# A change to a kernel

A Trainium2 kernel in raw Bass. Each change is traced through the code before it is run; then its result is given, and at the end why.

## The inputs

From the reference program:

~~~python
D_MODEL = 1024
BATCH = 1
SEQ = 512
DEPTH = 2
N_MIXERS = 2
N_POOL_LAYERS = (DEPTH + 1) // 2
N_SGU_LAYERS = DEPTH // 2
POOL_WINDOWS = (2, 4, 8, 16)
POOL_GROUPS = 4
POOL_WIDTH = D_MODEL
POOL_GROUP_DIM = POOL_WIDTH // POOL_GROUPS
SGU_CHUNK = 128
SGU_HEADS = 4
SGU_WIDTH = 2 * D_MODEL
SGU_HEAD_DIM = SGU_WIDTH // SGU_HEADS
N_EXPERTS = 64
TOP_K = 8
N_GROUPS = 8
TOPK_GROUPS = 4
EXPERT_DIM = D_MODEL // 4
SHARED_DIM = EXPERT_DIM
ROUTED_SCALE = 2.5
EXPERT_BLOCK = 128
DEEPNORM_ALPHA = (2 * DEPTH) ** 0.25
DEEPNORM_BETA = (8 * DEPTH) ** -0.25
LN_EPS = 1e-5
kernel_name = "hybrid_pool_sgu_moe_deepnorm"
_drawn_inputs = setup_inputs
def setup_inputs(seed: int = 0) -> dict:
    key = jax.random.key(seed)
    keys = iter(jax.random.split(key, 32))
    def nrm(shape, scale):
        return jax.random.normal(next(keys), shape, jnp.float32) * scale
    beta = DEEPNORM_BETA
    return {
        "x": nrm((BATCH, SEQ, D_MODEL), 1.0),
        "pool_w_in": nrm((N_POOL_LAYERS, D_MODEL, POOL_WIDTH), D_MODEL ** -0.5),
        "pool_w_grp": nrm((N_POOL_LAYERS, POOL_GROUPS, POOL_GROUP_DIM, POOL_GROUP_DIM), POOL_GROUP_DIM ** -0.5),
        "pool_scale": 1.0 + nrm((N_POOL_LAYERS, POOL_WIDTH), 0.1),
        "pool_w_out": nrm((N_POOL_LAYERS, POOL_WIDTH, D_MODEL), beta * POOL_WIDTH ** -0.5),
        "sgu_w_in": nrm((N_SGU_LAYERS, D_MODEL, 2 * SGU_WIDTH), D_MODEL ** -0.5),
        "sgu_b_in": nrm((N_SGU_LAYERS, 2 * SGU_WIDTH), 0.02),
        "sgu_ln_g": 1.0 + nrm((N_SGU_LAYERS, SGU_WIDTH), 0.1),
        "sgu_ln_b": nrm((N_SGU_LAYERS, SGU_WIDTH), 0.02),
        "sgu_w_s": nrm((N_SGU_LAYERS, SGU_HEADS, SGU_CHUNK, SGU_CHUNK), SGU_CHUNK ** -0.5),
        "sgu_b_s": 1.0 + nrm((N_SGU_LAYERS, SGU_HEADS, SGU_CHUNK), 0.1),
        "sgu_w_out": nrm((N_SGU_LAYERS, SGU_WIDTH, D_MODEL), beta * SGU_WIDTH ** -0.5),
        "ln_mix_g": 1.0 + nrm((DEPTH, D_MODEL), 0.1),
        "ln_mix_b": nrm((DEPTH, D_MODEL), 0.02),
        "moe_w_router": nrm((DEPTH, D_MODEL, N_EXPERTS), D_MODEL ** -0.5),
        "moe_router_bias": nrm((DEPTH, N_EXPERTS), 0.01),
        "moe_w_gate": nrm((DEPTH, N_EXPERTS, D_MODEL, EXPERT_DIM), D_MODEL ** -0.5),
        "moe_w_up": nrm((DEPTH, N_EXPERTS, D_MODEL, EXPERT_DIM), D_MODEL ** -0.5),
        "moe_w_down": nrm((DEPTH, N_EXPERTS, EXPERT_DIM, D_MODEL), beta * EXPERT_DIM ** -0.5),
        "moe_sh_gate": nrm((DEPTH, D_MODEL, SHARED_DIM), D_MODEL ** -0.5),
        "moe_sh_up": nrm((DEPTH, D_MODEL, SHARED_DIM), D_MODEL ** -0.5),
        "moe_sh_down": nrm((DEPTH, SHARED_DIM, D_MODEL), beta * SHARED_DIM ** -0.5),
        "ln_ffn_g": 1.0 + nrm((DEPTH, D_MODEL), 0.1),
        "ln_ffn_b": nrm((DEPTH, D_MODEL), 0.02),
    }
def setup_inputs(seed=0):
    import zlib
    import numpy as np
    out = dict(_drawn_inputs(seed))
    spreads = {}
    factors = {'sgu_b_in': 3.479, 'sgu_ln_b': 4.292}
    for name, (base, spread) in spreads.items():
        noise = np.random.default_rng([zlib.crc32(name.encode()), seed]).standard_normal(out[name].shape)
        drawn = base * np.exp(spread * noise) if base else spread * noise
        out[name] = __import__('jax').numpy.asarray(drawn.astype(out[name].dtype))
    for name, factor in factors.items():
        out[name] = (out[name] * factor).astype(out[name].dtype)
    return out
~~~

## The kernel

This version passes the check below. Parts that the changes do not touch are left out, as marked.

~~~python
from contextlib import ExitStack
import concourse.bass as bass
from concourse import mybir
ALU = mybir.AluOpType
# ... lines 5 to 10 stand in the diff
BANK = 512
CAP = 112
RING = 12
AHEAD = 5
ROWS = 4
WAYS = 4
# ... lines 17 to 26 left out
def hybrid_trunk(nc, x, pool_w_in, pool_w_grp, pool_scale, pool_w_out, sgu_w_in, sgu_b_in, sgu_ln_g, sgu_ln_b,
                 sgu_w_s, sgu_b_s, sgu_w_out, ln_mix_g, ln_mix_b, moe_w_router, moe_router_bias, moe_w_gate,
                 moe_w_up, moe_w_down, moe_sh_gate, moe_sh_up, moe_sh_down, ln_ffn_g, ln_ffn_b, out):
    _, S, D = x.shape
    DEPTH, E, _, F = moe_w_gate.shape
    T = S // P
    K = D // P
    J = F // P
# ... lines 35 to 38 left out
    SW = sgu_w_in.shape[2] // 2
    KS = SW // P
    HEADS = sgu_w_s.shape[1]
    ALPHA = (2 * DEPTH) ** 0.25
    HALF = D // 2
# ... lines 44 to 53 stand in the diff
        def sb(name, shape, dt=F32):
            return ctx.enter_context(nc.sbuf_tensor(name, shape, dt))
# ... lines 56 to 63 stand in the diff
        ones = sb("ones", [P, P])
# ... lines 65 to 69 left out
        scale_col = sb("scale_col", [P, K])
# ... lines 71 to 75 left out
        mv = sb("mv", [P, T, 2])
        std = sb("std", [P, T])
        rstd = sb("rstd", [P, T])
# ... lines 79 to 84 stand in the diff
            for d in dims:
                n *= d
            assert at + n <= WORK
            v = work[:, at:at + n]
            if len(dims) == 2:
                v = v.rearrange("p (a b) -> p a b", a=dims[0])
            if len(dims) == 3:
                v = v.rearrange("p (a b c) -> p a b c", a=dims[0], b=dims[1])
            return v, at + n
        gain_shift, end = area(0, 2, D)
        ZP = 16 + S
        z_pad, at = area(end, 2, ZP)
# ... lines 97 to 103 stand in the diff
        v_bias, at = area(at, 2, 256)
        wsT, at = area(at, HEADS, P)
        ws_sum, at = area(at, HEADS, P)
        bs_row, at = area(at, HEADS, P)
        ws_raw, _ = area(T * SW, HEADS, P)
        xg, at = area(end, WAYS, D)
        xgT, at = area(at, 2, K, CAP)
        sil, at = area(at, 2, J * CAP)
        hT, at = area(at, 2, J, CAP)
        y_at = at
        y_sb, at = area(at, WAYS, D)
        onehot, at = area(at, 2, T, CAP)
        slot_no, at = area(at, CAP)
        table, at = area(at, T, E * 3)
        posm, at = area(at, T, E)
        sh_sil, at = area(at, J, S)
        sh_hT, at = area(at, J, S)
        slots, at = area(at, E * 3)
# ... lines 122 to 139 left out
        gsum, r_at = area(r_at, T)
# ... lines 141 to 146 stand in the diff
        small = sem("small")
        rows_used = sem("rows_used")
        x_in = sem("x_in")
        gain_in = sem("gain_in")
        dve_step = sem("dve_step")
# ... lines 152 to 158 stand in the diff
        u_ps, u_sb, sp_ps, gated_ok = map(sem, ("u_ps", "u_sb", "sp_ps", "gated_ok"))
        names = ("mix_ps mix_res "
                 "x1_stored table_ok shg_ps sh_sil_ok sh_h_ok shy_ps base_ok "
                 "o_w o_onehot o_idx_ps o_idx o_gath o_gathered o_t o_xgt_a o_xgt_b o_h o_silu o_hok o_y o_ya o_yb o_scat o_scattered o_done").split()
        L = [{n: sem(f"{n}_{l}") for n in names} for l in range(DEPTH)]
        onehot_ok, idx_ps, idx_ok, t_ps, xgt_a, xgt_b, h_ps, silu_ok, h_ok, y_ps, ya, yb = map(
            sem, ("onehot_ok", "idx_ps", "idx_ok", "t_ps", "xgt_a", "xgt_b", "h_ps", "silu_ok", "h_ok", "y_ps", "ya", "yb"))
        gathered = [sem(f"gathered{i}") for i in range(WAYS)]
        scattered = [sem(f"scattered{i}") for i in range(WAYS)]
        rows_in = [sem(f"rows_in{i}") for i in range(ROWS)]
        logit_ps, score_ok, chosen_ok, pos_ps, slots_ok, zeroed = map(
# ... lines 170 to 180 stand in the diff
            return count(i, r, WAYS, 16) + 16 + l * 16 * (E // WAYS)
        def wait_scattered(eng, l):
            for b in range(WAYS):
                eng.wait_ge(scattered[b], 16 * (E // WAYS) * (l + 1))
        def gate_up_view(place):
            return ring[:, place, :].rearrange("p (c f) -> p c f", c=K)
        def down_view(place):
            return ring[:, place, :].rearrange("p (j d) -> p j d", j=J)
# ... lines 189 to 196 stand in the diff
                        yield "w", pool_w_in[0][:, u * 256:(u + 1) * 256].rearrange("(p c) f -> p c f", c=K)
                    yield "w", pool_w_grp[0].rearrange("g (k p) d -> p (g k) d", p=P)
                    for u in range(4):
                        yield "r", pool_w_out[0][u * 256:(u + 1) * 256, :].rearrange("(k p) d -> p k d", p=P)
                else:
                    for u in list(range(8, 16)) + list(range(8)):
# ... lines 203 to 230 stand in the diff
                sp.dma_start(ring[:, place, :], src).then_inc(landed[place], 16)
            def load_gate_up(l, i, r):
                wait(sp, h_ps, nth(l, i, r) - WAYS + 1)
                load(l, i, r, 0, moe_w_gate)
                load(l, i, r, 1, moe_w_up)
            def load_down(l, i, r):
                wait(sp, y_ps, nth(l, i, r) - WAYS + 1)
                load(l, i, r, 2, moe_w_down)
            def load_rows(l):
                wait_scattered(sp, l)
                sp.wait_ge(L[l]["o_done"], 1)
                picks = picked_dram[l].rearrange("(t p k) d -> t p (k d)", t=T, k=TOP)
                for n in range(T * TOP // 2):
                    g = l * T * TOP // 2 + n
                    wait(sp, rows_used, (g - ROWS + 1 if n >= ROWS else 0))
# ... lines 246 to 268 stand in the diff
                    i = body * WAYS
# ... lines 270 to 300 left out
        def _(pool):
# ... lines 302 to 348 left out
            for l in range(DEPTH):
# ... lines 350 to 352 left out
                else:
# ... lines 354 to 357 left out
                    for u in range(8):
# ... lines 359 to 362 left out
                        if u == 1:
# ... lines 364 to 370 stand in the diff
                    pool.dma_start(x1_dram[l][t * P:(t + 1) * P, :], x_tok[:, t, :]).then_inc(s["x1_stored"], 16)
# ... lines 372 to 426 left out
        def _(act):
            sc = nc.scalar
            chain = [0]
            def link(ins):
                chain[0] += 1
                ins.then_inc(act_step, 1)
                act.wait_ge(act_step, chain[0])
            with nc.allow_non_contiguous_dma(reason="per-channel columns, a few hundred numbers"):
                act.dma_start(scale_col[:, :], pool_scale[0].rearrange("(k p) -> p k", p=P)).then_inc(small, 16)
                act.dma_start(sgu_cols[:, 0, :], sgu_b_in[0, 0:SW].rearrange("(k p) -> p k", p=P)).then_inc(small, 16)
# ... lines 437 to 442 left out
            SMALL_ALL = 16 * (5 + DEPTH)
# ... lines 444 to 451 stand in the diff
                    if q == 0 and t == 0:
                        act.wait_ge(consts, 11)
                    sc.activation(std[:, t:t + 1], mv[:, t, 1:2], ACT.Sqrt, bias=eps[:, 0:1]).then_inc(norm_std, 1)
            def silu(l, i, r):
                g = nth(l, i, r)
                act.wait_ge(h_ps, g + 1)
# ... lines 458 to 465 left out
            def y_half(l, i, r):
                g, b = nth(l, i, r), r % WAYS
                act.wait_ge(y_ps, g + 1)
# ... lines 469 to 471 left out
                sc.activation(y_sb[0:CAP, b, 0:HALF], ps[2][0:CAP, :], ACT.Copy,
# ... lines 473 to 480 stand in the diff
                            act.wait_ge(small, SMALL_ALL)
# ... lines 482 to 496 stand in the diff
                    act.wait_ge(wsum_ps, 1)
                    sc.activation(ws_sum[:, :, :], ps[7][:, :].rearrange("p (h n) -> p h n", h=HEADS), ACT.Copy).then_inc(wsum_ok, 1)
                    for u in range(8):
                        for t in range(T):
# ... lines 501 to 506 stand in the diff
                                act.wait_ge(v_var, t + 1)
                                sc.activation(std[:, t:t + 1], mv[:, t, 1:2], ACT.Sqrt, bias=eps[:, 0:1]).then_inc(v_std, 1)
                        act.wait_ge(u_ps, j + 1)
                        if j == 0:
# ... lines 511 to 516 stand in the diff
                sc.activation(scores.rearrange("p t e -> p (t e)"), ps[6][:, 0:T * E], ACT.Sigmoid).then_inc(score_ok, 1)
                act.wait_ge(s["shg_ps"], 1)
                for j in range(J):
                    sc.activation(sh_sil[:, j, :], ps[j][:, :], ACT.Silu).then_inc(s["sh_sil_ok"], 1)
# ... lines 521 to 539 left out
                with act.If(n_most > CAP):
                    with act.Fori(0, E) as e:
                        n_e = act.value_load(counts_i[0:1, bass.ds(e, 1)], min_val=0, max_val=S)
                        with act.If(n_e > CAP):
                            for p in range(PASSES - 1):
# ... lines 545 to 552 left out
                                sc.activation(y_sb[0:CAP, 0, 0:HALF], ps[2][0:CAP, :], ACT.Copy,
                                              scale=slots[0:CAP, bass.ds(e * 3 + 2, 1)]).then_inc(s["o_ya"], 1)
# ... lines 555 to 559 left out
                            act.sem_inc(s["o_ya"], PASSES - 1)
# ... lines 561 to 566 stand in the diff
            ve = nc.vector
            chain = [0]
            def link(ins):
                chain[0] += 1
                ins.then_inc(dve_step, 1)
# ... lines 572 to 580 stand in the diff
                ve.bn_aggr(mv[:, t, :], stats[:, t, 0:2, :].rearrange("p a b -> p (a b)")).then_inc(norm_var, 1)
            def norm_apply(q, t):
# ... lines 583 to 593 stand in the diff
                ve.tensor_tensor(onehot[:, r % 2, :, :], slot_no.unsqueeze(1).to_broadcast([P, T, CAP]),
# ... lines 595 to 670 left out
            def place_tokens(l):
                s = L[l]
                dve.wait_ge(pos_ps, l + 1)
                flat = posm.rearrange("p t e -> p (t e)")
# ... lines 675 to 682 left out
            for g, w in enumerate(WINDOWS):
                m = ve.tensor_scalar(edge[:, g, :], edge[:, g, :], 1.0 / w, float(w), ALU.max, ALU.mult)
# ... lines 685 to 692 stand in the diff
                        z = z_pad[:, j % 2, :]
# ... lines 694 to 698 left out
                        link(ve.tensor_tensor(a[:, 16:32], a[:, 16:32], edge[:, g, :], ALU.mult))
                        m = ve.scalar_tensor_tensor(out=pooled[:, j, :], in0=a[:, 16:], scalar=1.0 / WINDOWS[g],
# ... lines 701 to 706 stand in the diff
                        for t in range(T):
# ... lines 708 to 743 stand in the diff
                    norm_stats(2 * l, t)
# ... lines 745 to 790 left out
                with dve.If(n_most > CAP):
                    wait_scattered(dve, l)
                    dve.wait_ge(ya, E * (l + 1))
                    with dve.Fori(0, E) as e:
# ... lines 795 to 824 left out
                            dve.sem_inc(s["o_yb"], PASSES - 1)
# ... lines 826 to 831 stand in the diff
                        n = t * (TOP // 2) + k
# ... lines 833 to 841 left out
        def _(pe):
            te = nc.tensor
            def turn(q):
                for t in range(T):
                    if q > 0:
                        pe.wait_ge(norm_done, (q - 1) * T + t + 1)
                    if t >= 2:
# ... lines 849 to 863 stand in the diff
                wait(pe, idx_ok, g)
# ... lines 865 to 892 left out
            def down(l, i, r):
# ... lines 894 to 904 left out
                m.then_inc(y_ps, 1)
            pe.wait_ge(consts, 11)
            for l in range(DEPTH):
                s = L[l]
                if l == 0:
# ... lines 910 to 918 stand in the diff
                            if 2 * g + jd >= 2:
                                pe.wait_ge(grp_sb, 2 * g + jd - 1)
                            for k in range(2):
                                m = te.matmul(ps[4 + jd][:, :], w[:, g, k, jd * P:(jd + 1) * P], pooled[:, 2 * g + k, :],
                                              start=(k == 0), stop=(k == 1))
# ... lines 924 to 943 stand in the diff
                    for h in range(HEADS):
                        m = te.transpose(ps[6][:, h * P:(h + 1) * P], ws_raw[:, h, :], ident[:, :])
                    m.then_inc(ws_ps, 1)
                    pe.wait_ge(ws_ok, 1)
# ... lines 948 to 960 stand in the diff
# ... lines 961 to 963 left out
                        if j >= 2:
                            pe.wait_ge(gated_ok, j - 1)
                        for t in range(T):
# ... lines 967 to 998 stand in the diff
                    pe.wait_ge(small, 16 * (5 + DEPTH))
                for t in range(T):
                    for c in range(K):
                        m = te.matmul(ps[6][:, t * E:(t + 1) * E], xT[:, c, t * P:(t + 1) * P], wr[:, l, c, :],
                                      start=(c == 0), stop=(c == K - 1))
# ... lines 1004 to 1010 stand in the diff
                                          start=(c == 0), stop=(c == K - 1))
                    m.then_inc(s["shg_ps"], 1)
                pe.wait_ge(score_ok, l + 1)
                pe.wait_ge(chosen_ok, l + 1)
                for t in range(T):
                    for b in range(t + 1):
                        te.matmul(ps[6][:, t * E:(t + 1) * E], before[:, :] if b == t else ones[:, :], chosen[:, b, :],
                                  start=(b == 0), stop=(b == t))
# ... lines 1019 to 1025 stand in the diff
                        n = 2 * t + h
# ... lines 1027 to 1031 left out
                        m.then_inc(s["shy_ps"], 1)
# ... lines 1033 to 1105 left out
def kernel(**inputs):
# ... lines 1107 to 1112 left out
    for name in _INS:
        a = _np.ascontiguousarray(inputs[name])
        arrays[f"in_{name}_dram"] = a
        args.append(nc.dram_tensor(f"in_{name}_dram", a.shape, _mybir.dt.from_np(a.dtype), kind="ExternalInput").ap())
    args.append(nc.dram_tensor("out_0_dram", tuple(inputs["x"].shape), _mybir.dt.float32, kind="ExternalOutput").ap())
# ... lines 1118 to 1120 left out
~~~

## The check

Each version is built for the chip and then run in the instruction-level simulator with its race detector on. The run must end, and the outputs must be finite and agree with the reference within bounds. A version can fail by a data race, a semaphore race, a deadlock, NaN or inf, wrong values, a read of memory that it has not written, or a refusal by the build. The simulator fills memory that was never written with NaN and refuses most reads of bytes that still belong to an earlier tile.

## Change 1, to the kernel above

~~~diff
--- before.py
+++ after.py
@@ -5,6 +5,7 @@
 ACT = mybir.ActivationFunctionType
 AX = mybir.AxisListType
 F32 = mybir.dt.float32
+F32R = mybir.dt.float32r
 U32 = mybir.dt.uint32
 I32 = mybir.dt.int32
 P = 128
@@ -44,10 +45,23 @@
     PASSES = -(-S // CAP)
     assert D == 1024 and S == 512 and F == 256 and E == 64 and SW == 2048 and RING == 3 * WAYS
     UNIT = 2 * D
+    LAG = 4
     LAST_BODY = (E - AHEAD) // WAYS
-    MIX_UNITS = (4 + 1 + 4 + 3, 8 + 8 + 8 + 3)
-    MIX_BASE = (0, MIX_UNITS[0] + 3 * E)
-    MOE_BASE = (MIX_UNITS[0], MIX_BASE[1] + MIX_UNITS[1])
+    RAW = (3, 4, 5, 0, 1, 2)
+    RAW_UNITS = (4 + 1 + 4, 8 + 8 + 8)
+    GROUP_UNIT = 4
+    OUT_UNITS = (4, 8)
+    SPLITS = (8, 24)
+    raw_at, moe_base, loaded = {}, [], [0] * RING
+    for l in range(DEPTH):
+        for m in range(RAW_UNITS[l]):
+            loaded[RAW[m % len(RAW)]] += 1
+            raw_at[l, m] = RAW[m % len(RAW)], 16 * loaded[RAW[m % len(RAW)]]
+        moe_base.append(list(loaded))
+        for u in range(3 * (E + 1)):
+            loaded[u % RING] += 1
+    split_units = [(l, m) for l in range(DEPTH) for m in range(RAW_UNITS[l]) if (l, m) != (0, GROUP_UNIT)]
+    split_no = {unit: n for n, unit in enumerate(split_units)}
     x1_dram = [nc.dram_tensor(f"mixed_rows_{l}", [S, D], F32, kind="Internal").ap() for l in range(DEPTH)]
     picked_dram = [nc.dram_tensor(f"picked_rows_{l}", [S * TOP, D], F32, kind="Internal").ap() for l in range(DEPTH)]
     with ExitStack() as ctx:
@@ -56,8 +70,14 @@
         def sem(name):
             return ctx.enter_context(nc.semaphore(name))
         ps = [ctx.enter_context(nc.psum_tensor(f"ps{i}", [P, BANK], F32)) for i in range(8)]
+        def alias(name, at, shape):
+            return nc.alloc_sbuf_tensor_at(name, shape, F32R, offset=at)
+        def next_place():
+            return -(-nc.sbuf_base // 32) * 32
+        ring_at = next_place()
         ring = sb("ring", [P, RING, UNIT])
         x_tok = sb("x_tok", [P, T, D])
+        xT_at = next_place()
         xT = sb("xT", [P, K, S])
         ident = sb("ident", [P, P])
         before = sb("before", [P, P])
@@ -79,6 +99,7 @@
         counts_i = sb("counts_i", [P, E], I32)
         most_i = sb("most_i", [P, 1], I32)
         WORK = 18432
+        work_at = next_place()
         work = sb("work", [P, WORK])
         def area(at, *dims):
             n = 1
@@ -97,7 +118,7 @@
         win_a, at = area(at, ZP)
         win_b, at = area(at, ZP)
         pooled, at = area(at, K, S)
-        pool_yT, at = area(at, K, S)
+        yT_at, at = at, at + 2 * K * S
         edge, at = area(at, len(WINDOWS), 16)
         v_tok, at = area(0, T, SW)
         gT, at = area(at, KS, S)
@@ -141,6 +162,14 @@
         grec, r_at = area(r_at, T)
         most, r_at = area(r_at, 1)
         assert r_at <= end_rows
+        xT_high = alias("xT_high", xT_at, [P, K, S])
+        xT_low = alias("xT_low", ring_at + 4 * UNIT * 6, [P, K, S])
+        w_high = [alias(f"w_high{i}", ring_at + 4 * UNIT * (8 + 2 * i), [P, UNIT]) for i in range(2)]
+        w_low = [alias(f"w_low{i}", ring_at + 4 * UNIT * (9 + 2 * i), [P, UNIT]) for i in range(2)]
+        yT_high = alias("yT_high", work_at + 4 * yT_at, [P, K, S])
+        yT_low = alias("yT_low", work_at + 4 * (yT_at + K * S), [P, K, S])
+        gT_high = alias("gT_high", work_at + 4 * T * SW, [P, KS, S])
+        gT_low = alias("gT_low", work_at, [P, T, SW])
         landed = [sem(f"landed{i}") for i in range(RING)]
         consts = sem("consts")
         const_step = sem("const_step")
@@ -152,7 +181,9 @@
         act_step = sem("act_step")
         out_stored = sem("out_stored")
         carrier = sem("carrier")
-        z_ps, z_sb, pooled_ok, grp_ps, grp_sb = map(sem, ("z_ps", "z_sb", "pooled_ok", "grp_ps", "grp_sb"))
+        high_ok, low_ok = sem("high_ok"), sem("low_ok")
+        out_used = sem("out_used")
+        z_ps, z_sb, pooled_ok, grp_ps, grp_hi, grp_sb = map(sem, ("z_ps", "z_sb", "pooled_ok", "grp_ps", "grp_hi", "grp_sb"))
         bias_in = [sem("bias_in0"), sem("bias_in1")]
         v_ps, v_add, v_sb, v_var, v_std, v_ok = map(sem, ("v_ps", "v_add", "v_sb", "v_var", "v_std", "v_ok"))
         ws_in, ws_cut, ws_ps, ws_ok, wsum_ps, wsum_ok = map(sem, ("ws_in", "ws_cut", "ws_ps", "ws_ok", "wsum_ps", "wsum_ok"))
@@ -170,11 +201,23 @@
             sem, ("logit_ps", "score_ok", "chosen_ok", "pos_ps", "slots_ok", "zeroed"))
         norm_var, norm_std, norm_done = map(sem, ("norm_var", "norm_std", "norm_done"))
         x_turned, xT_a, xT_b = map(sem, ("x_turned", "xT_a", "xT_b"))
-        def landed_count(n):
-            return 16 * (n // RING + 1)
         def expert_unit(l, i, r, k):
-            n = MOE_BASE[l] + 3 * r + k
-            return n % RING, i * 4 + landed_count(n)
+            u = 3 * (r + 1) + k
+            place = u % RING
+            return place, i * 4 + 16 * (moe_base[l][place] + u // RING + 1)
+        def wait_split_used(eng, n):
+            l, m = split_units[n]
+            q = m - (RAW_UNITS[l] - OUT_UNITS[l])
+            if q >= OUT_UNITS[l] - 2:
+                eng.wait_ge(L[l]["mix_ps"], 2 * T)
+            elif q >= 0:
+                eng.wait_ge(out_used, l * (OUT_UNITS[0] - 2) + q + 1)
+            elif l == 0:
+                eng.wait_ge(z_ps, 2 * m + 2)
+            elif m < 8:
+                eng.wait_ge(v_ps, T * (m + 1))
+            else:
+                eng.wait_ge(u_ps, 2 * (m - 8) + 2)
         def nth(l, i, r):
             return count(i, r) + l * E
         def uses(l, i, r):
@@ -189,8 +232,6 @@
         block = ctx.enter_context(nc.Block())
         @block.sync
         def _(sp):
-            for t in range(T):
-                sp.dma_start(x_tok[:, t, :], x[0, t * P:(t + 1) * P, :]).then_inc(x_in, 16)
             def mixer_sources(l):
                 if l == 0:
                     for u in range(4):
@@ -203,28 +244,13 @@
                         yield "w", sgu_w_in[0][:, u * 256:(u + 1) * 256].rearrange("(p c) f -> p c f", c=K)
                     for u in range(8):
                         yield "r", sgu_w_out[0][u * 256:(u + 1) * 256, :].rearrange("(k p) d -> p k d", p=P)
-                yield "w", moe_sh_gate[l].rearrange("(p c) f -> p c f", c=K)
-                yield "w", moe_sh_up[l].rearrange("(p c) f -> p c f", c=K)
-                yield "r", moe_sh_down[l].rearrange("(p j) d -> p j d", j=J)
-            def wait_mixer_unit(l, m):
-                s, u = L[l], m
-                if l == 0:
-                    if u < 4:
-                        return sp.wait_ge(z_ps, 2 * u + 2)
-                    if u < 5:
-                        return sp.wait_ge(grp_ps, K)
+            def wait_raw_used(l, m):
+                if (l, m) == (0, GROUP_UNIT):
+                    sp.wait_ge(grp_ps, K)
                 else:
-                    if u < 8:
-                        return sp.wait_ge(v_ps, T * (u + 1))
-                    if u < 16:
-                        return sp.wait_ge(u_ps, 2 * (u - 8) + 2)
-                u -= MIX_UNITS[l] - 3
-                if u < 0:
-                    sp.wait_ge(s["mix_ps"], 2 * T)
-                elif u < 2:
-                    sp.wait_ge(s["shg_ps"], u + 1)
-                else:
-                    sp.wait_ge(s["shy_ps"], 2 * T)
+                    sp.wait_ge(low_ok, split_no[l, m] + 1)
+            def last_raw(l, place):
+                return max(m for m in range(RAW_UNITS[l]) if raw_at[l, m][0] == place)
             def load(l, i, r, k, w):
                 place, _ = expert_unit(l, 0, r, k)
                 src = w[l, bass.ds(count(i, r), 1)].rearrange("o (p c) f -> p (o c f)", p=P)
@@ -246,23 +272,37 @@
                     half = n % (TOP // 2)
                     sp.dma_start(rows[n % ROWS], picks[n // (TOP // 2), :, half * 2 * D:(half + 1) * 2 * D]
                                  ).then_inc(rows_in[n % ROWS], 16)
-            EARLY = 6
+            EARLY = 3
             for l in range(DEPTH):
                 s = L[l]
                 for m, (kind, src) in enumerate(mixer_sources(l)):
-                    n = MIX_BASE[l] + m
                     if l > 0 and m == EARLY:
                         load_rows(l - 1)
-                    if m >= RING:
-                        wait_mixer_unit(l, m - RING)
+                    place = raw_at[l, m][0]
+                    if m >= len(RAW):
+                        wait_raw_used(l, m - len(RAW))
                     elif l > 0:
-                        sp.wait_ge(y_ps if m % 3 == 2 else h_ps, l * E - WAYS + m // 3 + 1)
-                    place = n % RING
+                        sp.wait_ge(y_ps if place % 3 == 2 else h_ps, l * E - (WAYS - 1 if place >= 3 else 0))
                     dst = ring[:, place, :].rearrange("p (c f) -> p c f", c=K if kind == "w" else 2)
                     sp.dma_start(dst, src).then_inc(landed[place], 16)
+                    if l == 0 and m == 0:
+                        for t in range(T):
+                            sp.dma_start(x_tok[:, t, :], x[0, t * P:(t + 1) * P, :]).then_inc(x_in, 16)
+                for k, w in enumerate((moe_sh_gate, moe_sh_up, moe_sh_down)):
+                    wait_raw_used(l, last_raw(l, k))
+                    sp.dma_start(ring[:, k, :].rearrange("p (c f) -> p c f", c=w.shape[1] // P),
+                                 w[l].rearrange("(p c) f -> p c f", p=P)).then_inc(landed[k], 16)
                 for r in range(WAYS):
                     for k, w in enumerate((moe_w_gate, moe_w_up, moe_w_down)):
-                        wait_mixer_unit(l, MIX_UNITS[l] - RING + 3 * r + k)
+                        place = expert_unit(l, 0, r, k)[0]
+                        if r == 0:
+                            wait_raw_used(l, last_raw(l, place))
+                        elif place < 3:
+                            sp.wait_ge(s["shy_ps"] if k == 2 else s["shg_ps"], 2 * T if k == 2 else k + 1)
+                        elif place < 8:
+                            sp.wait_ge(z_ps if l == 0 else u_ps, K if l == 0 else KS)
+                        else:
+                            sp.wait_ge(s["mix_ps"], 2 * T)
                         load(l, 0, r, k, w)
                 load_gate_up(l, 0, WAYS)
                 with sp.Fori(1, E // WAYS - 1) as body:
@@ -364,7 +404,7 @@
                             pool.wait_ge(ws_in, 32)
                             gp.affine_select(out=ws_raw, in_=ws_raw, compare_op=ALU.is_ge, fill=0.0, base=0,
                                              pattern=[[0, HEADS], [-1, P]], channel_multiplier=1).then_inc(ws_cut, 1)
-                    pool.wait_ge(sp_ps, KS)
+                    pool.wait_ge(s["mix_ps"], 2)
                     load_gain_shift(ln_mix_g[l], ln_mix_b[l])
                 for t in range(T):
                     pool.wait_ge(norm_done, 2 * l * T + t + 1)
@@ -444,8 +484,17 @@
             def turn(q):
                 for t in range(T):
                     act.wait_ge(x_turned, q * T + t + 1)
-                    sc.activation(xT[:, 0:4, t * P:(t + 1) * P],
-                                  ps[4 + 2 * (t % 2)][:, :].rearrange("p (c n) -> p c n", c=4), ACT.Copy).then_inc(xT_a, 1)
+                    for half in range(2 if q % 2 == 0 else 1):
+                        dst = xT_high if q % 2 == 0 else xT
+                        m = sc.activation(dst[:, 4 * half:4 * half + 4, t * P:(t + 1) * P],
+                                          ps[2 * (t % 2) + half][:, :].rearrange("p (c n) -> p c n", c=4), ACT.Copy)
+                    m.then_inc(xT_a, 1)
+            def split_high(n):
+                place, there = raw_at[split_units[n]]
+                act.wait_ge(landed[place], there)
+                if n >= 2:
+                    wait_split_used(act, n - 2)
+                sc.activation(w_high[n % 2][:, :], ring[:, place, :], ACT.Copy).then_inc(high_ok, 1)
             def norm(q):
                 for t in range(T):
                     act.wait_ge(norm_var, q * T + t + 1)
@@ -473,8 +522,15 @@
                               scale=slots[0:CAP, bass.ds(count(i, r) * 3 + 2, 1)]).then_inc(ya, 1)
             for l in range(DEPTH):
                 s = L[l]
+                if l == 0:
+                    split_high(0)
                 turn(2 * l)
                 if l == 0:
+                    split_high(1)
+                    def y_high(jd):
+                        act.wait_ge(grp_ps, jd + 1)
+                        sc.activation(yT_high[:, jd, :], ps[4 + jd % 2][:, :], ACT.Copy,
+                                      scale=scale_col[:, jd:jd + 1]).then_inc(grp_hi, 1)
                     for j in range(K):
                         act.wait_ge(z_ps, j + 1)
                         if j == 0:
@@ -482,15 +538,15 @@
                         if j >= 2:
                             act.wait_ge(pooled_ok, j - 1)
                         sc.activation(z_pad[:, j % 2, 16:], ps[j % 4][:, :], ACT.Copy).then_inc(z_sb, 1)
-                        if j % 2 == 1 and j >= 3:
-                            for jd in (j - 3, j - 2):
-                                act.wait_ge(grp_ps, jd + 1)
-                                sc.activation(pool_yT[:, jd, :], ps[4 + jd % 2][:, :], ACT.Copy,
-                                              scale=scale_col[:, jd:jd + 1]).then_inc(grp_sb, 1)
-                    for jd in (K - 2, K - 1):
-                        act.wait_ge(grp_ps, jd + 1)
-                        sc.activation(pool_yT[:, jd, :], ps[4 + jd % 2][:, :], ACT.Copy,
-                                      scale=scale_col[:, jd:jd + 1]).then_inc(grp_sb, 1)
+                        if j % 2 == 1:
+                            split_high(j // 2 + 2)
+                            if j >= 3:
+                                y_high(j - 3)
+                                y_high(j - 2)
+                    y_high(K - 2)
+                    y_high(K - 1)
+                    split_high(6)
+                    split_high(7)
                 else:
                     act.wait_ge(ws_ps, 1)
                     sc.activation(wsT[:, :, :], ps[6][:, :].rearrange("p (h n) -> p h n", h=HEADS), ACT.Copy).then_inc(ws_ok, 1)
@@ -501,6 +557,7 @@
                             act.wait_ge(v_add, u * T + t + 1)
                             blk = v_tok[:, t, u * 256:(u + 1) * 256]
                             sc.activation(blk, blk, ACT.Gelu_apprx_tanh).then_inc(v_sb, 1)
+                        split_high(SPLITS[0] + u + 2)
                     for j in range(KS):
                         if j == 1:
                             for t in range(T):
@@ -511,6 +568,10 @@
                             act.wait_ge(ws_ps, 1)
                         sc.activation(gT[:, j, :], ps[4 + j % 2][:, :], ACT.Gelu_apprx_tanh,
                                       bias=sgu_cols[:, 0, j:j + 1]).then_inc(u_sb, 1)
+                        if j % 2 == 1:
+                            split_high(SPLITS[0] + 8 + j // 2 + 2)
+                    for q in range(2, OUT_UNITS[1]):
+                        split_high(SPLITS[0] + 16 + q)
                 norm(2 * l)
                 turn(2 * l + 1)
                 act.wait_ge(logit_ps, l + 1)
@@ -561,6 +622,9 @@
                         act.nop()
                 with act.Else():
                     act.nop()
+                if l + 1 < DEPTH:
+                    split_high(SPLITS[0])
+                    split_high(SPLITS[0] + 1)
                 norm(2 * l + 1)
         @block.vector
         def _(dve):
@@ -572,9 +636,22 @@
                 dve.wait_ge(dve_step, chain[0])
             def turn(q):
                 for t in range(T):
+                    banks = [ps[2 * (t % 2) + half][:, :].rearrange("p (c n) -> p c n", c=4) for half in range(2)]
                     dve.wait_ge(x_turned, q * T + t + 1)
-                    ve.tensor_copy(xT[:, 4:8, t * P:(t + 1) * P],
-                                   ps[5 + 2 * (t % 2)][:, :].rearrange("p (c n) -> p c n", c=4)).then_inc(xT_b, 1)
+                    if q % 2:
+                        ve.tensor_copy(xT[:, 4:8, t * P:(t + 1) * P], banks[1]).then_inc(xT_b, 1)
+                        continue
+                    dve.wait_ge(xT_a, q * T + t + 1)
+                    for half in range(2):
+                        at = (slice(None), slice(4 * half, 4 * half + 4), slice(t * P, (t + 1) * P))
+                        m = ve.tensor_tensor(xT_low[at], banks[half], xT_high[at].bitcast(F32), ALU.subtract)
+                    m.then_inc(xT_b, 1)
+            def split_low(n):
+                place, there = raw_at[split_units[n]]
+                dve.wait_ge(landed[place], there)
+                dve.wait_ge(high_ok, n + 1)
+                ve.tensor_tensor(w_low[n % 2][:, :], ring[:, place, :], w_high[n % 2][:, :].bitcast(F32),
+                                 ALU.subtract).then_inc(low_ok, 1)
             def norm_stats(q, t):
                 for h in range(2):
                     link(ve.bn_stats(stats[:, t, h, :], x_tok[:, t, h * HALF:(h + 1) * HALF]))
@@ -583,11 +660,12 @@
                 dve.wait_ge(norm_std, q * T + t + 1)
                 link(ve.reciprocal(rstd[:, t:t + 1], std[:, t:t + 1]))
                 xt = x_tok[:, t, :]
-                link(ve.tensor_scalar(xt, xt, mv[:, t, 0:1], rstd[:, t:t + 1], ALU.subtract, ALU.mult))
                 if t == 0:
                     dve.wait_ge(gain_in, 32 * (q + 1))
-                link(ve.tensor_tensor(xt, xt, gain_shift[:, 0, :], ALU.mult))
-                ve.tensor_tensor(xt, xt, gain_shift[:, 1, :], ALU.add).then_inc(norm_done, 1)
+                link(ve.scalar_tensor_tensor(out=xt, in0=xt, scalar=mv[:, t, 0:1], in1=gain_shift[:, 0, :],
+                                             op0=ALU.subtract, op1=ALU.mult))
+                ve.scalar_tensor_tensor(out=xt, in0=xt, scalar=rstd[:, t:t + 1], in1=gain_shift[:, 1, :],
+                                        op0=ALU.mult, op1=ALU.add).then_inc(norm_done, 1)
             def onehot_of(l, i, r):
                 g = nth(l, i, r)
                 wait(dve, idx_ps, g - 1)
@@ -685,8 +763,16 @@
             link(m)
             for l in range(DEPTH):
                 s = L[l]
+                if l == 0:
+                    split_low(0)
                 turn(2 * l)
                 if l == 0:
+                    split_low(1)
+                    def y_low(jd):
+                        dve.wait_ge(grp_hi, jd + 1)
+                        ve.scalar_tensor_tensor(out=yT_low[:, jd, :], in0=ps[4 + jd % 2][:, :],
+                                                scalar=scale_col[:, jd:jd + 1], in1=yT_high[:, jd, :].bitcast(F32),
+                                                op0=ALU.mult, op1=ALU.subtract).then_inc(grp_sb, 1)
                     for j in range(K):
                         g = j // 2
                         dve.wait_ge(z_sb, j + 1)
@@ -701,6 +787,15 @@
                                                     in1=z[:, 16:], op0=ALU.mult, op1=ALU.subtract)
                         m.then_inc(pooled_ok, 1)
                         dve.wait_ge(pooled_ok, j + 1)
+                        if j % 2 == 1:
+                            split_low(j // 2 + 2)
+                            if j >= 3:
+                                y_low(j - 3)
+                                y_low(j - 2)
+                    y_low(K - 2)
+                    y_low(K - 1)
+                    split_low(6)
+                    split_low(7)
                 else:
                     for u in range(8):
                         dve.wait_ge(bias_in[u % 2], 16 * (u // 2 + 1))
@@ -708,36 +803,50 @@
                             dve.wait_ge(v_ps, u * T + t + 1)
                             ve.tensor_tensor(v_tok[:, t, u * 256:(u + 1) * 256], ps[t][:, 0:256], v_bias[:, u % 2, :],
                                              ALU.add).then_inc(v_add, 1)
+                        split_low(SPLITS[0] + u + 2)
                     for t in range(T):
                         dve.wait_ge(v_sb, 7 * T + t + 1)
                         for h in range(4):
                             link(ve.bn_stats(stats[:, t, h, :], v_tok[:, t, h * 512:(h + 1) * 512]))
                         ve.bn_aggr(mv[:, t, :], stats[:, t, :, :].rearrange("p a b -> p (a b)")).then_inc(v_var, 1)
+                    split_low(SPLITS[0] + 10)
                     for t in range(T):
                         dve.wait_ge(v_std, t + 1)
                         link(ve.reciprocal(rstd[:, t:t + 1], std[:, t:t + 1]))
                         ve.tensor_scalar(v_tok[:, t, :], v_tok[:, t, :], mv[:, t, 0:1], rstd[:, t:t + 1],
                                          ALU.subtract, ALU.mult).then_inc(v_ok, 1)
+                    split_low(SPLITS[0] + 11)
                     dve.wait_ge(wsum_ok, 1)
-                    for j in range(KS):
+                    def gate(j):
                         h = j * HEADS // KS
                         tail = v_bias[:, j % 2, 0:P]
                         link(ve.scalar_tensor_tensor(out=tail, in0=ws_sum[:, h, :], scalar=sgu_cols[:, 2, j:j + 1],
                                                      in1=bs_row[:, h, :], op0=ALU.mult, op1=ALU.add))
                         dve.wait_ge(sp_ps, j + 1)
-                        bank = ps[6 + j % 2][:, :].rearrange("p (t n) -> p t n", t=T)
+                        flat = ps[6 + j % 2][:, :]
+                        bank = flat.rearrange("p (t n) -> p t n", t=T)
                         link(ve.scalar_tensor_tensor(out=bank, in0=bank, scalar=sgu_cols[:, 1, j:j + 1],
                                                      in1=tail.unsqueeze(1).to_broadcast([P, T, P]),
                                                      op0=ALU.mult, op1=ALU.add))
                         dve.wait_ge(u_sb, j + 1)
-                        m = ve.tensor_tensor(gT[:, j, :], gT[:, j, :], ps[6 + j % 2][:, :], ALU.mult)
-                        m.then_inc(gated_ok, 1)
-                        dve.wait_ge(gated_ok, j + 1)
+                        link(ve.tensor_tensor(flat, gT[:, j, :], flat, ALU.mult))
+                        link(ve.tensor_copy(gT_high[:, j, :], flat))
+                        ve.tensor_tensor(gT_low[:, :, j * P:(j + 1) * P], bank,
+                                         gT_high[:, j, :].bitcast(F32).rearrange("p (t n) -> p t n", t=T),
+                                         ALU.subtract).then_inc(gated_ok, 1)
+                    for w in range(2, 8):
+                        gate(2 * w - LAG)
+                        gate(2 * w - LAG + 1)
+                        split_low(SPLITS[0] + 8 + w + 2)
+                    for j in range(KS - LAG, KS):
+                        gate(j)
+                    for q in range(2, OUT_UNITS[1]):
+                        split_low(SPLITS[0] + 16 + q)
                 for t in range(T):
                     for h in range(2):
                         dve.wait_ge(s["mix_ps"], 2 * t + h + 1)
                         xt = x_tok[:, t, h * HALF:(h + 1) * HALF]
-                        m = ve.scalar_tensor_tensor(out=xt, in0=xt, scalar=ALPHA, in1=ps[2 * (t % 2) + h][:, :],
+                        m = ve.scalar_tensor_tensor(out=xt, in0=xt, scalar=ALPHA, in1=ps[2 * t + h][:, :],
                                                     op0=ALU.mult, op1=ALU.add)
                         m.then_inc(s["mix_res"], 1)
                     dve.wait_ge(s["mix_res"], 2 * t + 2)
@@ -826,6 +935,9 @@
                         dve.nop()
                 with dve.Else():
                     dve.nop()
+                if l + 1 < DEPTH:
+                    split_low(SPLITS[0])
+                    split_low(SPLITS[0] + 1)
                 dve.wait_ge(s["base_ok"], 2 * T)
                 for t in range(T):
                     for k in range(TOP // 2):
@@ -849,15 +961,27 @@
                         pe.wait_ge(xT_a, q * T + t - 1)
                         pe.wait_ge(xT_b, q * T + t - 1)
                     for c in range(K):
-                        m = te.transpose(ps[4 + 2 * (t % 2) + c // 4][:, (c % 4) * P:(c % 4 + 1) * P],
+                        m = te.transpose(ps[2 * (t % 2) + c // 4][:, (c % 4) * P:(c % 4 + 1) * P],
                                          x_tok[:, t, bass.ds(c, P, step=K)], ident[:, :])
                     m.then_inc(x_turned, 1)
                 pe.wait_ge(xT_a, q * T + T)
                 pe.wait_ge(xT_b, q * T + T)
-            def mixer_unit(l, m):
-                n = MIX_BASE[l] + m
-                pe.wait_ge(landed[n % RING], landed_count(n))
-                return n % RING
+            def split_unit(l, m):
+                n = split_no[l, m]
+                pe.wait_ge(low_ok, n + 1)
+                return w_high[n % 2], w_low[n % 2]
+            def product3(out, left, right, first, last):
+                te.matmul(out, left[0], right[0], start=first, stop=False)
+                te.matmul(out, left[0], right[1], start=False, stop=False)
+                return te.matmul(out, left[1], right[0], start=False, stop=last)
+            def by_column(halves, at):
+                return [w[:, :].rearrange("p (c f) -> p c f", c=K)[:, at[0], at[1]] for w in halves]
+            def x_part(c, tokens):
+                return xT_high[:, c, tokens], xT_low[:, c, tokens]
+            def shared_unit(l, k):
+                place, there = expert_unit(l, 0, -1, k)
+                pe.wait_ge(landed[place], there)
+                return place
             def token_list(l, i, r):
                 g = nth(l, i, r)
                 pe.wait_ge(onehot_ok, g + 1)
@@ -910,9 +1034,9 @@
                     pe.wait_ge(x_in, 16 * T)
                     turn(0)
                     def group_product(g):
-                        place = MIX_BASE[0] + 4
+                        place, there = raw_at[0, GROUP_UNIT]
                         if g == 0:
-                            mixer_unit(0, 4)
+                            pe.wait_ge(landed[place], there)
                         w = ring[:, place, :].rearrange("p (g k d) -> p g k d", g=4, k=2)
                         pe.wait_ge(pooled_ok, 2 * g + 2)
                         for jd in range(2):
@@ -924,20 +1048,18 @@
                             m.then_inc(grp_ps, 1)
                     for j in range(K):
                         if j % 2 == 0:
-                            place = mixer_unit(0, j // 2)
+                            w = split_unit(0, j // 2)
                         if j >= 4:
                             pe.wait_ge(z_sb, j - 3)
-                        w = gate_up_view(place)
                         for c in range(K):
-                            m = te.matmul(ps[j % 4][:, :], w[:, c, (j % 2) * P:(j % 2 + 1) * P], xT[:, c, :],
-                                          start=(c == 0), stop=(c == K - 1))
+                            m = product3(ps[j % 4][:, :], by_column(w, (c, slice((j % 2) * P, (j % 2 + 1) * P))),
+                                         x_part(c, slice(0, S)), c == 0, c == K - 1)
                         m.then_inc(z_ps, 1)
                         if j % 2 == 1 and j >= 3:
                             group_product((j - 3) // 2)
                     group_product(3)
                     pe.wait_ge(z_sb, K)
                     pe.wait_ge(grp_sb, K)
-                    mid, n_out, first = pool_yT, 4, 5
                 else:
                     turn(2)
                     pe.wait_ge(ws_cut, 1)
@@ -948,13 +1070,13 @@
                     te.matmul(ps[7][:, :], ones[:, :], wsT[:, :, :].rearrange("p h n -> p (h n)"),
                               start=True, stop=True).then_inc(wsum_ps, 1)
                     for u in range(8):
-                        w = gate_up_view(mixer_unit(1, u))
+                        w = split_unit(1, u)
                         for t in range(T):
                             if u >= 1:
                                 pe.wait_ge(v_add, (u - 1) * T + t + 1)
                             for c in range(K):
-                                m = te.matmul(ps[t][:, 0:256], xT[:, c, t * P:(t + 1) * P], w[:, c, :],
-                                              start=(c == 0), stop=(c == K - 1))
+                                m = product3(ps[t][:, 0:256], x_part(c, slice(t * P, (t + 1) * P)),
+                                             by_column(w, (c, slice(0, 256))), c == 0, c == K - 1)
                             m.then_inc(v_ps, 1)
                     def spatial(j):
                         h = j * HEADS // KS
@@ -967,32 +1089,43 @@
                             m = te.matmul(ps[6 + j % 2][:, t * P:(t + 1) * P], v_tok[:, t, j * P:(j + 1) * P],
                                           wsT[:, h, :], start=True, stop=True)
                         m.then_inc(sp_ps, 1)
-                    LAG = 4
                     for j in range(KS):
                         if j % 2 == 0:
-                            w = gate_up_view(mixer_unit(1, 8 + j // 2))
+                            w = split_unit(1, 8 + j // 2)
                         if j >= 2:
                             pe.wait_ge(u_sb, j - 1)
                         for c in range(K):
-                            m = te.matmul(ps[4 + j % 2][:, :], w[:, c, (j % 2) * P:(j % 2 + 1) * P], xT[:, c, :],
-                                          start=(c == 0), stop=(c == K - 1))
+                            m = product3(ps[4 + j % 2][:, :], by_column(w, (c, slice((j % 2) * P, (j % 2 + 1) * P))),
+                                         x_part(c, slice(0, S)), c == 0, c == K - 1)
                         m.then_inc(u_ps, 1)
                         if j >= LAG:
                             spatial(j - LAG)
                     for j in range(KS - LAG, KS):
                         spatial(j)
                     pe.wait_ge(gated_ok, KS)
-                    mid, n_out, first = gT, 8, 16
-                places = [mixer_unit(l, first + u) for u in range(n_out)]
+                def mixed(k, t):
+                    if l == 0:
+                        return yT_high[:, k, t * P:(t + 1) * P], yT_low[:, k, t * P:(t + 1) * P]
+                    return gT_high[:, k, t * P:(t + 1) * P], gT_low[:, t, k * P:(k + 1) * P]
+                def out_product(q, w, t, h):
+                    for kk in range(2):
+                        k = 2 * q + kk
+                        cols = slice(kk * D + h * HALF, kk * D + (h + 1) * HALF)
+                        m = product3(ps[2 * t + h][:, :], mixed(k, t), (w[0][:, cols], w[1][:, cols]),
+                                     k == 0, k == 2 * OUT_UNITS[l] - 1)
+                    return m
+                first = RAW_UNITS[l] - OUT_UNITS[l]
+                for q in range(OUT_UNITS[l] - 2):
+                    w = split_unit(l, first + q)
+                    for t in range(T):
+                        for h in range(2):
+                            m = out_product(q, w, t, h)
+                    m.then_inc(out_used, 1)
+                last_two = [(q, split_unit(l, first + q)) for q in range(OUT_UNITS[l] - 2, OUT_UNITS[l])]
                 for t in range(T):
                     for h in range(2):
-                        n = 2 * t + h
-                        if n >= 4:
-                            pe.wait_ge(s["mix_res"], n - 3)
-                        for k in range(2 * n_out):
-                            w = down_view(places[k // 2])
-                            m = te.matmul(ps[2 * (t % 2) + h][:, :], mid[:, k, t * P:(t + 1) * P],
-                                          w[:, k % 2, h * HALF:(h + 1) * HALF], start=(k == 0), stop=(k == 2 * n_out - 1))
+                        for q, w in last_two:
+                            m = out_product(q, w, t, h)
                         m.then_inc(s["mix_ps"], 1)
                 turn(2 * l + 1)
                 if l == 0:
@@ -1004,7 +1137,7 @@
                 m.then_inc(logit_ps, 1)
                 pe.wait_ge(s["mix_res"], 2 * T)
                 for k in range(2):
-                    w = gate_up_view(mixer_unit(l, first + n_out + k))
+                    w = gate_up_view(shared_unit(l, k))
                     for j in range(J):
                         for c in range(K):
                             m = te.matmul(ps[2 * k + j][:, :], w[:, c, bass.ds(j, P, step=J)], xT[:, c, :],
@@ -1019,7 +1152,7 @@
                 for b in range(T):
                     m = te.matmul(ps[6][:, T * E:(T + 1) * E], ones[:, :], chosen[:, b, :], start=(b == 0), stop=(b == T - 1))
                 m.then_inc(pos_ps, 1)
-                w = down_view(mixer_unit(l, first + n_out + 2))
+                w = down_view(shared_unit(l, 2))
                 pe.wait_ge(s["sh_h_ok"], J)
                 for t in range(T):
                     for h in range(2):
~~~

### Trace

1. Hunks in order.
   - F32R, `LAG` and the tables `RAW`, `raw_at`, `moe_base`, `split_no`.
   - Address-fixed aliases: `xT_high` on xT, `xT_low` on ring places 6–7, `w_high`/`w_low` on 8/10 and 9/11, `yT_*` and `gT_*` on work.
   - Semaphores `high_ok`, `low_ok`, `out_used`, `grp_hi`; new landed arithmetic and `wait_split_used`.
   - SP load order, `EARLY` 3, reuse waits; Pool gain wait.
   - ACT and DVE split calls, `turn` on banks 0–3, `norm_apply` as two fused ops, `gate`.
   - PE `product3`, and the out product over all eight banks.

2. Alias extents. xT_low is 8*512 = 4096 floats, two units, so places 6–7. The raw places are 0–5. In work, yT starts at 2048+1056+528+528+4096 = 8256 and ends at 16448; edge ends at 16512, below 18432. gT_low covers 0–8192 (v_tok) and gT_high 8192–16384 (gT). `slot_no` at 13824 and `table` now lie under yT. Their writers are left out. In layer 1 the gT area already covered these addresses, so a single initial write could not serve both layers; where the layer 0 write stands is not printed.

3. Landed counts. Layer 0 raw units m=0..8 go to 3,4,5,0,1,2,3,4,5. `moe_base[0]` is 1 for places 0–2 and 2 for 3–5. The shared units take r=-1, u=0..2: place 0 waits 16*(1+0+1) = 32. Expert r=3 gives u=12, place 0: 48. Each body adds `i * 4` = 16, one load per place. The total is 195 = 16*12+3, matching `range(3 * (E + 1))`. Each reload waits for the previous use, so no two loads of one place overlap.

4. Does SP overwrite a raw unit early? m=6 (place 3) waits low_ok 1. The low split waits high_ok, so both readers are finished. Place 1 holds the group unit, released by `grp_ps, K`. Experts at 6–7 wait z_ps K or u_ps KS, after xT_low's last read; those at 8–11 wait mix_ps 2T. Layer 1's place 3 waits h_ps 61, and expert 60 is the last on 3–5. Places 0–2 wait 64. Closed.

5. Does `load_rows` at m=3 deadlock? It waits on rows_used, which DVE raises after split_low(8) and (9). Those need raw (1,0) and (1,1), issued at m=0 and 1, before load_rows. It runs through.

6. Do the layer 1 splits at the end of layer 0 hit expert weights? ACT writes place 8 (experts r%4==1, down) and place 10. Its y_half waits `y_ps, g + 1` for each expert, so PE is past the regular ones. DVE follows through high_ok. The overflow lines are partly left out; ACT goes through its own o_ya work before the split.

7. Layer 0 order. ACT at j=1 does split_high(2), which needs z_ps 2, already met. At j=3 it does split_high(3) (z_ps 4), then y_high(0) and (1), needing group_product(0), which PE issues after z 3 with pooled_ok 2; DVE supplied that. DVE's j=3 ends with split_low(3), y_low(0), y_low(1). At j=5 group_product(1) needs grp_sb 1, raised there. split_high(6) needs out_used 1; PE starts the out product at grp_sb 8, and DVE does y_low(7) before split_low(6). split_high(7) needs out_used 2. No cycle.

8. Layer 1, v and u phases. Splits 8,9; 10–17; 18–25; 26–31 occur in the same order on ACT and DVE, 32 units in all. split_high(10) waits v_ps 4. split_low(18) needs split_high(18), which ACT issues after j=1; ACT's v_var waits there are fed by DVE before split_low(18). split_low(19) needs ACT after j=3, u_ps 4; PE j=2 needs low_ok 18, already there. At w=2, gate(0) and gate(1) need sp_ps 2, after PE j=5; PE j=4 needs low_ok 19. At w=7, gate(11) needs sp_ps 12 after j=15; PE j=14 uses n=23 from w=5, whose gates need only sp_ps 8. spatial(15) needs gated_ok 14, produced in the tail. split_high(26) needs out_used 2+1 = 3, after gated_ok 16. split_high(31) needs out_used 8, PE's sixth layer 1 unit. It terminates.

9. Could gT_low destroy v_tok before spatial reads it? gate(j) writes columns j*P of every t, and spatial(j) reads just those; `sp_ps, j + 1` precedes the write. gain_shift occupies 0–2048, exactly gT_low's t=0 block. Pool waits mix_ps 2, both halves of t=0. The Trainium skill says matmuls complete in program order, so the earlier q products are covered too.

10. PSUM. In an even turn ACT reads both banks, and DVE waits xT_a before reading the same banks. turn(1) reuses 0–3 after norm_done t+1, which follows that t's mix_res. Logits use ps[6] after turn's t=3 wait on norm_done 4, past the residual read. The out product takes 0–7: z_sb and grp_sb clear 0–5 in layer 0; in layer 1 v_ok covers 0–3 and gated_ok covers 4–7. y_low reads after grp_hi. Each accumulation group has its own bank, so `start` clears no neighbour, as the Trainium skill's zero region requires.

11. Gate dependencies: the PSUM product, the gT_high copy and the earlier steps are linked, and the gT_low subtract comes after. Removing the wait on gated_ok leaves the next gate with the other tail buffer and the other bank. Each VectorE op takes one PSUM tensor input, within the skill's limit; PSUM writes are 4-byte.

12. Values. `norm_apply` gives ((x−mean)*g)*rstd+b, unchanged algebra. product3 drops only low*low. Raw layouts match: `(c f)` with c=8 for columns, two rows of D for the out weights. scale_col reaches DVE through grp_hi after ACT's wait on small. The high and low operands are all written as F32R by ACT or DVE.

13. The riskiest access is gT_low over v_tok and then under gain_shift, closed by `sp_ps, j + 1` and `pool.wait_ge(s["mix_ps"], 2)`. The remaining doubt lies in unprinted MoE initialisation and the alias allocation. The forecast is a pass.

Verdict before the run: it passes the check (chance of passing: 82 in 100).

### Result

The version passed the check.

## Why change 1 passed

A near version failed with a data race:

~~~text
RaceCondition: Single-core race (core 0)
WRITE(gT_low_58) without proper synchronization with prior op WRITE(work) that updates gain_in to 96, but this WRITE only waited on gain_in >= 64. The prior op is SDMA packets on SWDGE queue 0 (qPoolDynamic) engines 0,1,2,3,4,5,6,7,8,9,10,11,12,13,14,15 (#147 on engine 0).
Prior Instruction I-881 :  PL DMACopy out=[dt.float32@work_set+1024:[[18432, 128], [1, 1024]]] in=[dt.float32@in_ln_mix_b_dram_set+1024:[[0, 128], [1, 1024]]] queue=qPoolDynamic mode=Copy oob_is_err=True cce_op=AluOpType.bypass single_packet=False ant_dge_precooked=False  update:S[gain_in]+=16
[cut]
~~~

From that version to this one:

~~~diff
--- before.py
+++ after.py
@@ -405,5 +405,5 @@
                             gp.affine_select(out=ws_raw, in_=ws_raw, compare_op=ALU.is_ge, fill=0.0, base=0,
                                              pattern=[[0, HEADS], [-1, P]], channel_multiplier=1).then_inc(ws_cut, 1)
-                    pool.wait_ge(sp_ps, KS)
+                    pool.wait_ge(s["mix_ps"], 2)
                     load_gain_shift(ln_mix_g[l], ln_mix_b[l])
                 for t in range(T):
~~~

The risky place is the first 2048 floats of `work`. `gain_shift` sits there, and `gT_low = alias("gT_low", work_at, [P, T, SW])` puts its t=0 block on the same floats. In layer 1 the split gate output is written there by `gate(j)` and read by PE in the out product.

The line that keeps it right is `pool.wait_ge(s["mix_ps"], 2)`. The second increment follows both halves of t=0. PE takes each q in turn, and the Trainium skill says matmuls complete in program order, so every read of the t=0 block is over by then. The DVE writes precede those reads through `pe.wait_ge(gated_ok, KS)`.

The near version differs only in waiting `sp_ps, KS`. That count says the spatial products are done, not that DVE has written or PE has read `gT_low`. Its message shows a `gT_low` write that had waited only for `gain_in >= 64`, unordered with the DMA of `in_ln_mix_b` raising it to 96, at `work_set+1024`. The rule, from the message and the code, is that two writes to the same bytes need an order.

Before the change the old wait sufficed: `gT` began at float 8192, and only `v_tok`, last read by the spatial products, lay under `gain_shift`. What a chip does with the near version is not run.

The trace in hindsight. The forecast was right. Step 9 decided it, with the t=0 block, 0–2048, and the `mix_ps` wait; the near run bears it out.

Step 10 is false in "Each accumulation group has its own bank": the logits put four groups in `ps[6]` at `t * E`, and `spatial` puts four in one bank. They run one after another in disjoint columns, so nothing breaks.

The other recounted figures stand, among them 195 loads and 32 split units.

Steps 2 and 6 rested partly on left-out lines, the writers of `slot_no` and the overflow path. The pass settles the first for the simulator, along with the alias allocation doubted in step 13. It settles the overflow path only if some expert's count in the run exceeded `CAP`, which is not shown.

To carry over. When an alias gives a second owner to memory that a DMA reloads, check that the reload's wait counts the new owner's last read, not the previous owner's.
